# A change to a kernel

A Trainium2 kernel in raw Bass. Each change is traced through the code before it is run; then its result is given, and at the end why.

## The inputs

From the reference program:

~~~python
D_MODEL = 1024
BATCH = 1
SEQ = 1024
DEPTH = 1
N_META = 16
HG_HEADS = 8
HG_DK = 128
HG_DV = D_MODEL // HG_HEADS
HG_KWIDTH = HG_HEADS * HG_DK
HG_VWIDTH = HG_HEADS * HG_DV
CHUNK = 64
SUB = 16
POOL_WINDOWS = (2, 4, 8, 16)
POOL_GROUPS = len(POOL_WINDOWS)
POOL_WIDTH = D_MODEL
POOL_GDIM = POOL_WIDTH // POOL_GROUPS
EPS = 1e-6
IN_SIZES = (HG_KWIDTH, HG_KWIDTH, HG_VWIDTH, HG_VWIDTH, POOL_WIDTH, POOL_WIDTH, D_MODEL, D_MODEL)
IN_COLS = sum(IN_SIZES)
kernel_name = 'hybrid_hgrn2_pool_block'
_drawn_inputs = setup_inputs
def setup_inputs(seed: int = 0) -> dict:
    key = jax.random.key(seed)
    ks = jax.random.split(key, 13)
    nrm = jax.random.normal
    d = D_MODEL
    f32 = jnp.float32
    return {
        'x': nrm(ks[0], (BATCH, SEQ, d), f32),
        'meta_tokens': nrm(ks[1], (N_META, d), f32),
        'norm_w': 1.0 + 0.02 * nrm(ks[2], (DEPTH, d), f32),
        'w_in': nrm(ks[3], (DEPTH, d, IN_COLS), f32) * d ** -0.5,
        'b_in': 0.01 * nrm(ks[4], (DEPTH, IN_COLS), f32),
        'lb_logits': 0.1 * nrm(ks[5], (DEPTH + 1, HG_KWIDTH), f32),
        'hg_norm_w': 1.0 + 0.02 * nrm(ks[6], (DEPTH, HG_VWIDTH), f32),
        'pool_w': nrm(ks[7], (DEPTH, POOL_GROUPS, POOL_GDIM, POOL_GDIM), f32) * POOL_GDIM ** -0.5,
        'pool_scale': 1.0 + 0.02 * nrm(ks[8], (DEPTH, POOL_WIDTH), f32),
        'w_down_hg': nrm(ks[9], (DEPTH, HG_VWIDTH, d), f32) * HG_VWIDTH ** -0.5,
        'w_down_pool': nrm(ks[10], (DEPTH, POOL_WIDTH, d), f32) * POOL_WIDTH ** -0.5,
        'w_out': nrm(ks[11], (DEPTH, d, d), f32) * d ** -0.5,
        'final_norm_w': 1.0 + 0.02 * nrm(ks[12], (d,), f32),
    }
def setup_inputs(seed=0):
    import zlib
    import numpy as np
    out = dict(_drawn_inputs(seed))
    spreads = {}
    factors = {'meta_tokens': 4.583,
     'norm_w': 3.662,
     'b_in': 6.119,
     'hg_norm_w': 8.0,
     'pool_scale': 8.0,
     'final_norm_w': 2.89}
    for name, (base, spread) in spreads.items():
        noise = np.random.default_rng([zlib.crc32(name.encode()), seed]).standard_normal(out[name].shape)
        drawn = base * np.exp(spread * noise) if base else spread * noise
        out[name] = jnp.asarray(drawn.astype(out[name].dtype))
    for name, factor in factors.items():
        out[name] = (out[name] * factor).astype(out[name].dtype)
    return out
~~~

## The kernel

This version passes the check below. Parts that the changes do not touch are left out, as marked.

~~~python
from contextlib import ExitStack
import concourse.bass as bass
from concourse import mybir
ALU = mybir.AluOpType
ACT = mybir.ActivationFunctionType
AX = mybir.AxisListType
F32 = mybir.dt.float32
F32R = mybir.dt.float32r
U8 = mybir.dt.uint8
ds = bass.ds
P = 128
D = 1024
NK = D // P
SEQ = 1024
META = 16
L = META + SEQ
HEADS = 8
CHUNKS = SEQ // P
LEVELS = 7
HALF = 512
WINDOWS = (2, 4, 8, 16)
EPS = 1e-6
Q, F, V, G, U, PG, MH, MP = range(8)
WITH_META = ((0, 348), (348, 346), (694, 346))
# ... lines 25 to 30 stand in the diff
def stream_order():
    order = []
    for j in range(HEADS):
        order += [("in", 8 * F + j), ("in", 8 * V + j), ("in", 8 * Q + j)]
        if j:
# ... lines 36 to 49 left out
def first_unit(j):
    return 0 if isinstance(j, int) and j == 0 else j * 10 - 2
def first_block(j):
    return 0 if isinstance(j, int) and j == 0 else j * 4 - 1
class Steps:
    def __init__(self, eng, sem):
        self.eng, self.sem, self.base, self.n = eng, sem, 0, 0
    def mark(self, instruction):
        instruction.then_inc(self.sem, 1)
        self.n += 1
    def settle(self):
        self.eng.wait_ge(self.sem, self.base + self.n)
    def enter(self, i, i0, per):
        self.start = self.base + self.n
        self.base, self.n = (i - i0) * per + self.start, 0
    def leave(self, per, times):
        assert self.n == per, (self.n, per)
        self.base, self.n = self.start + per * times, 0
def hybrid_block(nc, x, meta, norm_w, wstream, pool_w, b_in, lb_logits, hg_norm_w, pool_scale, final_norm_w, out):
    names = ExitStack()
# ... lines 70 to 76 stand in the diff
            "state_done", "o_mm", "o_squared", "o_mean", "o_rstd", "o_normed", "o_tr", "a_done", "gate_done",
            "smp_stored0", "smp_stored1", "part_made", "part_stored0", "part_stored1",
            "pooled_done", "pgate_done", "pw_loaded", "pw_hi_done", "pw_lo_done", "c_done",
            "spill_loaded0", "spill_loaded1", "merged_done",
            "fnw_loaded", "xr_loaded0", "xr_loaded1", "z_done", "z_squared", "z_mean", "z_rstd",
            "row_done", "row_stored0", "row_stored1", "vec_step", "act_step",
        ]
        S = {n: names.enter_context(nc.semaphore(n)) for n in sem_names}
        here = [16512]
        def at(name, shape, dtype, offset=None):
            size = 4 if dtype != U8 else 1
            for n in shape[1:]:
                size *= n
            if offset is None:
                offset = here[0]
                here[0] += (size + 31) // 32 * 32
            return nc.alloc_sbuf_tensor_at(name, shape, dtype, offset=offset), offset
        h_hi, _ = at("h_hi", [P, NK, L], F32R)
        h_lo, _ = at("h_lo", [P, NK, L], F32R)
        a_hi, a_hi_at = at("a_hi", [P, NK, SEQ], F32R)
        a_lo, a_lo_at = at("a_lo", [P, NK, SEQ], F32R)
        raw, _ = at("raw", [P, 2, D], F32)
        w_hi, _ = at("w_hi", [P, 2, D], F32R)
        w_lo, _ = at("w_lo", [P, 2, D], F32R)
        bias, _ = at("bias", [P, 8, 8], F32)
        cur, _ = at("cur", [P, 3, 8], F32)
        lb, _ = at("lb", [P, HEADS], F32)
        one_minus_lb, _ = at("one_minus_lb", [P, HEADS], F32)
        hgw, _ = at("hgw", [P, HEADS], F32)
        psc, _ = at("psc", [P, NK], F32)
        logits, _ = at("logits", [P, 2, HEADS], F32)
        lexp, _ = at("lexp", [P, 2, HEADS], F32)
        lmax, _ = at("lmax", [P, HEADS], F32)
        x_ss, _ = at("x_ss", [P, 16], F32)
        x_ms, _ = at("x_ms", [P, 16], F32)
        x_rs, _ = at("x_rs", [P, 16], F32)
        o_ss, _ = at("o_ss", [P, CHUNKS], F32)
        o_ms, _ = at("o_ms", [P, CHUNKS], F32)
        o_rs, _ = at("o_rs", [P, CHUNKS], F32)
        minus_half, _ = at("minus_half", [P, 16], F32)
        ones, _ = at("ones", [P, 8], F32)
        ident, _ = at("ident", [P, P], F32)
        top = here[0]
        fg, _ = at("fg", [P, L], F32)
        sn, _ = at("sn", [P, L], F32)
        qr, _ = at("qr", [P, SEQ], F32)
        vt, _ = at("vt", [P, L], F32)
        gt, _ = at("gt", [P, SEQ], F32)
        gs, _ = at("gs", [P, HALF], F32)
        qt, _ = at("qt", [P, SEQ], F32)
        kt, _ = at("kt", [P, L], F32)
        tree, _ = at("tree", [P, L], F32)
        vv, _ = at("vv", [P, SEQ], F32)
        vm, _ = at("vm", [META, P], F32)
# ... lines 131 to 138 stand in the diff
        last = 4 * (NK - 1) * SEQ
        att, _ = at("att", [P, SEQ], F32, a_hi_at + last)
        ek, _ = at("ek", [P, SEQ], F32, a_lo_at + last)
        xin, _ = at("xin", [P, 3, D], F32, a_hi_at)
        nw, _ = at("nw", [P, D], F32, a_hi_at + 12288)
        hrow, _ = at("hrow", [P, 2, D], F32, a_hi_at + 16384)
        xsq, _ = at("xsq", [P, D], F32, a_hi_at + 24576)
        here[0] = top
        sm, _ = at("sm", [P, 2, HALF], F32)
        yb, _ = at("yb", [P, 2, HALF], F32)
        part, _ = at("part", [P, 2, HALF], F32)
        here[0] = top
        uu, _ = at("uu", [P, 2, L], F32)
        pool_a, _ = at("pool_a", [P, L], F32)
        pool_b, _ = at("pool_b", [P, L], F32)
        p_hi, _ = at("p_hi", [P, 2, SEQ], F32R)
        p_lo, _ = at("p_lo", [P, 2, SEQ], F32R)
        pg, _ = at("pg", [P, 2, SEQ], F32)
        pgs, _ = at("pgs", [P, HALF], F32)
        mx, _ = at("mx", [P, 2, HALF], F32)
        pw, _ = at("pw", [P, 512], F32)
        pw_hi, _ = at("pw_hi", [P, 512], F32R)
        pw_lo, _ = at("pw_lo", [P, 512], F32R)
# ... lines 162 to 164 left out
        sp_in, _ = at("sp_in", [P, 2, HALF], F32)
        pt_in, _ = at("pt_in", [P, 2, HALF], F32)
        mg, _ = at("mg", [P, 2, HALF], F32)
        wo0_hi, _ = at("wo0_hi", [P, NK, HALF], F32R)
        wo0_lo, _ = at("wo0_lo", [P, NK, HALF], F32R)
        assert here[0] <= 229368, here[0]
        zz, _ = at("zz", [P, CHUNKS, HALF], F32, a_hi_at + 16384)
        z1, _ = at("z1", [P, 2, HALF], F32, a_lo_at + 16384)
        xr, _ = at("xr", [P, 2, HALF], F32, a_lo_at + 20480)
        ob, _ = at("ob", [P, 2, HALF], F32, a_lo_at + 24576)
        fnw, _ = at("fnw", [P, D], F32, a_lo_at + 28672)
        row, _ = at("row", [P, 2, D], F32, yp_at)
        z_ss, _ = at("z_ss", [P, 2, CHUNKS], F32, yp_at + 8192)
        z_ms, _ = at("z_ms", [P, CHUNKS], F32, yp_at + 8320)
        z_rs, _ = at("z_rs", [P, CHUNKS], F32, yp_at + 8352)
        zsq, _ = at("zsq", [P, HALF], F32, yp_at + 8448)
        wo1_hi = a_hi[:, :, :].rearrange("p k t -> p (k t)")[:, 0:NK * HALF].rearrange("p (k n) -> p k n", k=NK)
        wo1_lo = a_lo[:, :, :].rearrange("p k t -> p (k t)")[:, 0:NK * HALF].rearrange("p (k n) -> p k n", k=NK)
        acc = [names.enter_context(nc.psum_tensor(f"acc{n}", [P, HALF], F32)) for n in range(4)]
        lev = names.enter_context(nc.psum_tensor("lev", [P, HALF], F32))
        misc = [names.enter_context(nc.psum_tensor(f"misc{n}", [P, HALF], F32)) for n in range(2)]
# ... lines 186 to 199 left out
        def level_view(t, m, h):
            return t.rearrange("p (b h j) -> p b h j", h=2, j=1 << m)[:, :, h, :]
# ... lines 202 to 210 left out
        def _(sp):
            sp.dma_start(xin[0:META, 0, :], meta[:, :]).then_inc(x_loaded[0], 16)
# ... lines 213 to 216 left out
            for i in range(3, CHUNKS + 1):
                sp.wait_ge(S["h_row"], i - 2)
# ... lines 219 to 229 left out
        def _(pool):
            steps = Steps(pool, S["pool_step"])
            steps.mark(pool.memset(ident[:, :], 0.0))
            steps.mark(pool.memset(minus_half[:, :], -0.5))
            steps.mark(pool.memset(ones[:, :], 1.0))
# ... lines 235 to 260 stand in the diff
            with pool.Fori(0, HEADS - 1) as r:
                o_rstd(r)
            def store_smp(n, u):
                for h in range(2):
                    pool.wait_ge(S["acc_read"], u + h + 1)
# ... lines 266 to 271 left out
            with pool.Fori(0, NK) as n:
                for h in range(2):
                    pool.wait_ge(S["part_made"], n * 2 + (h + 1))
                    pool.dma_start(part_dram[n, h], part[:, h, :]).then_inc(part_stored[h], 16)
            for h in range(2):
                pool.wait_ge(part_stored[h], 16 * NK)
                pool.wait_ge(smp_stored[h], 16 * NK)
# ... lines 279 to 282 left out
            pool.wait_ge(S["c_done"], 16)
# ... lines 284 to 288 left out
            with pool.Fori(1, NK) as n:
                for h in range(2):
                    pool.wait_ge(S["merged_done"], n * 2 + (h - 1))
                    load_spills(n, h)
            pool.wait_ge(S["acc_done"], U_OUT)
            pool.dma_start(fnw[:, :], final_norm_w[0:1, :].to_broadcast([P, D])).then_inc(S["fnw_loaded"], 16)
# ... lines 295 to 312 left out
        def _(act):
# ... lines 314 to 316 left out
            for dst, src in params:
                act.dma_start(dst, src).then_inc(S["params_loaded"], 16)
            act.dma_start(nw[:, :], norm_w[0:1, :].to_broadcast([P, D])).then_inc(S["norm_row_loaded"], 16)
            def split_hi(b, slot, free, dst=None, left=None):
                if left is not None:
                    act.wait_ge(S["acc_read"], left)
                act.wait_ge(raw_loaded[slot], b * 8 + (16 - 8 * slot))
                after(act, S["acc_done"], free)
                src = raw[:, slot, :] if dst is None else raw[:, slot, :].rearrange("p (k n) -> p k n", k=2)
                act.activation(w_hi[:, slot, :] if dst is None else dst, src, ACT.Copy).then_inc(S["w_hi_ready"], 1)
            def square_x(i):
                rows = tile_of(i)[0]
# ... lines 329 to 331 left out
                act.activation(xsq[0:rows, :], xin[0:rows, i % 3, :], ACT.Square,
                               accum_out=x_ss[0:rows, i:i + 1]).then_inc(S["x_squared"], 1)
            def h_high(i):
                rows, col = tile_of(i)
                act.wait_ge(S["h_tr"], i + 1)
                for q in range(2):
# ... lines 338 to 345 stand in the diff
            h_high(0)
            square_x(2)
            h_high(1)
# ... lines 349 to 356 stand in the diff
                    one = ds(m, 1) if not isinstance(m, int) else slice(m, m + 1)
                    steps.mark(act.activation(cur[:, row:row + 1, :], bias[:, one, :], ACT.Copy, scale=scale))
                copied(0, n, 1.0)
                if negate:
                    copied(1, n, -1.0)
                if before is not None:
                    copied(2, before, 1.0)
                steps.settle()
            def leave(u, bank, dst, n, func, part=None, row=0):
# ... lines 366 to 380 stand in the diff
            def leave_g(r, u, k):
                after(act, S["a_done"], r * 2)
                after(act, S["gate_done"], r * 2 + k)
                leave(u + 8 + k, BANKS10[8 + k], gt[:, k * HALF:(k + 1) * HALF], HALF, ACT.Identity, G, 2)
                act.activation(gs[:, :], acc[BANKS10[8 + k]][:, :], ACT.Sigmoid, bias=cur[:, 2, G:G + 1]) \
                    .then_inc(S["acc_read"], 1)
            def leave_gm(n, u, banks):
                act.wait_ge(S["acc_read"], u)
                biases(n, HEADS - 1)
                for h in range(2):
                    after(act, smp_stored[h], 16 * n)
                    leave(u + h, banks[h], gm[:, h, :], HALF, ACT.Sigmoid, MP) \
                        .then_inc(S["acc_read"], 1)
            def copy_v(r):
# ... lines 395 to 397 left out
                act.activation(vm[:, :], small[0:META, VM], ACT.Copy).then_inc(S["v_copied"], 1)
            def copy_k(r):
                act.wait_ge(S["k_tr"], r + 1)
                for q in range(2):
                    act.activation(ek[:, q * HALF:(q + 1) * HALF], misc[q][:, :], ACT.Copy)
                act.activation(km[:, :], small[0:META, KM], ACT.Copy).then_inc(S["k_copied"], 1)
            def square_o(r):
                act.wait_ge(S["o_mm"], r + 1)
                for q in range(2):
                    ins = act.activation(ek[:, q * HALF:(q + 1) * HALF], misc[q][:, :], ACT.Square)
# ... lines 408 to 420 stand in the diff
                split_hi(b + 1, 0, u, left=u)
# ... lines 422 to 431 stand in the diff
                leave_q(u, 1, BANKS10)
                split_hi(b + 4, 1, u + 8)
                leave_g(r, u, 0)
                square_o(r)
# ... lines 436 to 457 left out
            def mix_body(n, free):
# ... lines 459 to 461 left out
                for h in range(2):
                    after(act, S["part_made"], free + h)
                    leave(u + h, h, sm[:, h, :], HALF, ACT.Sigmoid, MH).then_inc(S["acc_read"], 1)
                split_hi(b + 2, 0, u + 2)
                for h in range(2):
                    leave(u + 2 + h, 2 + h, yb[:, h, :], HALF, ACT.Copy).then_inc(S["acc_read"], 1)
# ... lines 468 to 472 left out
            for h in range(2):
                act.wait_ge(part_stored[h], 16 * NK)
                act.wait_ge(smp_stored[h], 16 * NK)
            def pool_body(g):
# ... lines 477 to 480 left out
                for k in range(3):
                    c0, n = WITH_META[k]
                    leave(u + k, BANKS14[k], uu[:, 0, c0:c0 + n], n, ACT.Identity, U) \
                        .then_inc(S["acc_read"], 1)
                split_hi(b + 2, 0, u + 3)
                for k in range(3):
                    c0, n = WITH_META[k]
                    leave(u + 3 + k, BANKS14[3 + k], uu[:, 1, c0:c0 + n], n, ACT.Identity, U, 2) \
                        .then_inc(S["acc_read"], 1)
                split_hi(b + 3, 1, u + 6)
                act.wait_ge(S["pw_loaded"], g * 16 + 16)
                act.activation(pw_hi[:, :], pw[:, :], ACT.Copy).then_inc(S["pw_hi_done"], 1)
                after(act, S["c_done"], g * 4)
                for k in range(4):
# ... lines 495 to 500 left out
                    act.activation(pgs[:, :], acc[BANKS14[6 + k]][:, :], ACT.Sigmoid, bias=cur[:, row, PG:PG + 1]) \
                        .then_inc(S["acc_read"], 1)
                for k in range(4):
                    after(act, S["c_done"], g * 4 + (k - 1))
                    leave(u + 10 + k, BANKS14[10 + k], mx[:, k % 2, :], HALF, ACT.Copy).then_inc(S["acc_read"], 1)
# ... lines 506 to 510 left out
            act.wait_ge(S["c_done"], 16)
            def down_block(n, bank, split):
                split()
                for h in range(2):
                    after(act, S["merged_done"], n * 2 + (h - 1))
                    leave(n * 2 + (U_DOWN + h), bank + h, yp[:, h, :], HALF, ACT.Copy).then_inc(S["acc_read"], 1)
            down_block(0, 0, lambda: split_hi(BLK_DOWN + 1, 1, U_DOWN))
            down_block(1, 2, lambda: split_hi(BLK_DOWN + 2, 0, U_DOWN + 2))
            with act.Fori(1, NK // 2 - 1) as i:
# ... lines 520 to 530 stand in the diff
                if v:
                    act.wait_ge(S["z_squared"], v)
                src = zz[:, t, :] if n == 0 else z1[:, t % 2, :]
                act.activation(zsq[:, :], src, ACT.Square, accum_out=z_ss[:, n, t:t + 1]).then_inc(S["z_squared"], 1)
            for q in range(4):
                split_hi(BLK_OUT + 4 + q, q % 2, U_OUT, wo1_hi[:, 2 * q:2 * q + 2, :])
            act.wait_ge(S["merged_done"], 2 * NK)
            for v in range(2 * CHUNKS):
                after(act, S["z_done"], v - 1)
                leave(U_OUT + v, v % 4, ob[:, v % 2, :], HALF, ACT.Copy).then_inc(S["acc_read"], 1)
                if v:
                    square_z(v - 1)
            square_z(2 * CHUNKS - 1)
        @block.tensor
        def _(pe):
            def three(out_ap, lhs, rhs, first, final):
                pairs = ((lhs[0], rhs[0]), (lhs[0], rhs[1]), (lhs[1], rhs[0]))
# ... lines 548 to 558 stand in the diff
                if part == 1:
                    ins.then_inc(S["acc_done"], 1)
            def unit(u, bank, slot, rhs, cols):
                for part in range(2):
                    half_unit(u, bank, slot, rhs, cols, part)
            def weights(b):
                pe.wait_ge(S["w_lo_ready"], b + 1)
            def h_transposes(i):
                rows = tile_of(i)[0]
                pe.wait_ge(S["h_row"], i + 1)
                after(pe, S["h_lo_done"], i - 1)
                for k in range(NK):
                    o = (k % 4) * P
                    ins = pe.transpose(h_banks[i % 2][k // 4][:, o:o + rows], hrow[0:rows, i % 2, k * P:(k + 1) * P],
                                       ident[0:rows, 0:rows])
                ins.then_inc(S["h_tr"], 1)
            def v_transposes(r):
                pe.wait_ge(S["acc_read"], first_unit(r) + 6)
# ... lines 577 to 580 left out
                pe.transpose(small[0:META, VM], vt[:, 0:META], ident[:, :]).then_inc(S["v_tr"], 1)
            def diagonal(r):
                pe.wait_ge(S["prepared"], r + 1)
                pe.wait_ge(S["v_copied"], r + 1)
                for c in range(CHUNKS):
                    pe.matmul(small[:, c:c + 1], ek[:, c * P:(c + 1) * P], ones[:, 0:1], start=True, stop=True)
# ... lines 587 to 595 stand in the diff
                pe.wait_ge(S["level_done"], r * LEVELS + LEVELS)
                after(pe, S["a_done"], r * 2)
                for c in range(CHUNKS):
                    pe.transpose(misc[c // 4][:, (c % 4) * P:(c % 4 + 1) * P],
                                 kt[:, META + c * P:META + (c + 1) * P], ident[:, :])
                pe.transpose(small[0:META, KM], kt[:, 0:META], ident[:, :]).then_inc(S["k_tr"], 1)
            def k_times_v(r):
                pe.wait_ge(S["k_copied"], r + 1)
                pe.matmul(small[:, KVM], km[:, :], vm[:, :], start=True, stop=True)
                for c in range(CHUNKS - 1):
                    s = slice(c * P, (c + 1) * P)
                    ins = pe.matmul(misc[c // 4][:, (c % 4) * P:(c % 4 + 1) * P], ek[:, s], vv[:, s],
                                    start=True, stop=True)
                ins.then_inc(S["kv_mm"], 1)
            def outputs(r):
                pe.wait_ge(S["state_done"], r + 1)
                for c in range(CHUNKS):
# ... lines 613 to 615 left out
                    ins = pe.matmul(dst, att[:, s], vv[:, s], start=False, stop=True)
                ins.then_inc(S["o_mm"], 1)
            def o_transposes(r, v_next):
# ... lines 619 to 621 left out
                for c in range(CHUNKS):
                    ins = pe.transpose(misc[c // 4][:, (c % 4) * P:(c % 4 + 1) * P], on[:, c * P:(c + 1) * P],
                                       ident[:, :])
                ins.then_inc(S["o_tr"], 1)
# ... lines 626 to 636 stand in the diff
                elif pos == 16:
                    k_times_v(r)
                elif pos == 18:
                    outputs(r)
# ... lines 641 to 655 stand in the diff
                    for k, c in enumerate(cols):
                        for part in range(2):
                            stage(2 * (u0 + k) + part, j - 1, o_before)
                            if k == 0 and part == 0:
                                weights(b + blk)
# ... lines 661 to 685 left out
            with pe.Fori(0, 4) as g:
# ... lines 687 to 693 left out
                for k in range(4):
                    o, c0 = k // 2, (k % 2) * HALF
                    pe.wait_ge(S["acc_read"], u + (8 + k))
                    for i in range(2):
                        w = slice(i * 256 + o * P, i * 256 + (o + 1) * P)
# ... lines 699 to 718 stand in the diff
        @block.vector
# ... lines 720 to 731 stand in the diff
                dve.tensor_scalar(x_ms[0:rows, i:i + 1], x_ss[0:rows, i:i + 1], 1.0 / D, EPS, ALU.mult, ALU.add) \
                    .then_inc(S["x_mean"], 1)
            def h_row(i):
                rows = tile_of(i)[0]
                dve.wait_ge(S["x_rstd"], i + 1)
                after(dve, S["h_tr"], i - 1)
                dve.scalar_tensor_tensor(hrow[0:rows, i % 2, :], xin[0:rows, i % 3, :], x_rs[0:rows, i:i + 1],
                                         nw[0:rows, :], ALU.mult, ALU.mult).then_inc(S["h_row"], 1)
            def h_low(i):
                rows, col = tile_of(i)
                dve.wait_ge(S["h_hi_done"], i + 1)
                for q in range(2):
                    src = h_banks[i % 2][q][:, :].rearrange("p (k t) -> p k t", k=4)[:, :, 0:rows]
                    ks, ts = slice(4 * q, 4 * q + 4), slice(col, col + rows)
                    ins = dve.tensor_tensor(h_lo[:, ks, ts], src, h_hi[:, ks, ts].bitcast(F32), ALU.subtract)
                ins.then_inc(S["h_lo_done"], 1)
            def split_lo(b, slot, dst=None, hi=None):
                dve.wait_ge(S["w_hi_ready"], b + 1)
                src = raw[:, slot, :]
                if dst is None:
                    dst, hi = w_lo[:, slot, :], w_hi[:, slot, :]
                else:
                    src = src.rearrange("p (k n) -> p k n", k=2)
# ... lines 755 to 772 stand in the diff
            steps.mark(dve.reciprocal(lmax[:, :], lmax[:, :]))
            steps.settle()
# ... lines 775 to 786 stand in the diff
            def diagonal():
                data = small[:, 0:CHUNKS].rearrange("p (c o) -> p c o", o=1).to_broadcast([P, CHUNKS, P])
                keep = dmask[:, :].rearrange("p (o t) -> p o t", o=1).to_broadcast([P, CHUNKS, P])
                steps.mark(dve.copy_predicated(att[:, :].rearrange("p (c t) -> p c t", t=P), keep, data))
            def level(r, m):
                now, x0 = tree_at(m)
                up, _ = tree_at(m + 1)
                pairs = now if m <= 3 else now[:, x0:]
                pairs = pairs.rearrange("p (b h) -> p b h", h=2)
                dve.wait_ge(S["level_mm"], r * LEVELS + m + 1)
                steps.mark(dve.tensor_tensor(up, pairs[:, :, 0], pairs[:, :, 1], ALU.mult))
                j = 1 << m
                if m == 0:
                    diagonal()
                    steps.settle()
                keys = kt[:, :] if m <= 3 else kt[:, META:L]
# ... lines 803 to 811 stand in the diff
                    .then_inc(S["level_done"], 1)
                steps.settle()
            def states(r):
                dve.wait_ge(S["kv_mm"], r + 1)
                decay, _ = tree_at(LEVELS)
                steps.mark(dve.tensor_copy(st[:, 0:P], small[:, KVM]))
                for c in range(CHUNKS - 1):
                    steps.settle()
                    ins = dve.scalar_tensor_tensor(st[:, (c + 1) * P:(c + 2) * P], st[:, c * P:(c + 1) * P],
# ... lines 821 to 824 left out
                ins.then_inc(S["state_done"], 1)
            def normalise_o(r):
# ... lines 827 to 831 left out
                for q in range(2):
                    rs = o_rs[:, 4 * q:4 * q + 4].rearrange("p (c o) -> p c o", o=1).to_broadcast([P, 4, P])
                    ins = dve.tensor_tensor(on[:, q * HALF:(q + 1) * HALF].rearrange("p (c d) -> p c d", d=P),
                                            misc[q][:, :].rearrange("p (c d) -> p c d", d=P), rs, ALU.mult)
                ins.then_inc(S["o_normed"], 1)
            def gate(r, u, k):
                dve.wait_ge(S["acc_read"], u + (9 + k))
# ... lines 839 to 841 left out
            def gated_o(r):
                dve.wait_ge(S["gate_done"], r * 2 + 2)
                dve.wait_ge(S["o_tr"], r + 1)
                for q in range(2):
# ... lines 846 to 850 left out
                    dve.tensor_tensor(a_hi[:, ds(r, 1), s], o, g, ALU.mult)
                    steps.mark(dve.tensor_tensor(pr, o, g, ALU.mult))
                    steps.settle()
                    dve.tensor_tensor(a_lo[:, ds(r, 1), s], pr, a_hi[:, ds(r, 1), s].bitcast(F32), ALU.subtract) \
# ... lines 855 to 860 stand in the diff
                split_lo(b + 1, 0)
                level(r, 0)
                if o_before:
                    gated_o(r - 1)
                level(r, 1)
                level(r, 2)
                split_lo(b + 2, 1)
                level(r, 3)
                level(r, 4)
                level(r, 5)
# ... lines 871 to 881 stand in the diff
                head_body(j, True)
            steps.leave(PER_HEAD, HEADS - 2)
            r, u, b = HEADS - 1, first_unit(HEADS), first_block(HEADS)
            prepare(r)
            split_lo(b + 1, 0)
# ... lines 887 to 906 left out
            def mix_body(n, stored):
# ... lines 908 to 910 left out
                for h in range(2):
                    dve.wait_ge(S["acc_read"], u + (3 + h))
                    after(dve, part_stored[h], stored)
                    dve.tensor_tensor(part[:, h, :], sm[:, h, :], yb[:, h, :], ALU.mult).then_inc(S["part_made"], 1)
# ... lines 915 to 917 left out
            def pooled(g, k, u):
                w, src = WINDOWS[g], uu[:, k, :]
                dve.wait_ge(S["acc_read"], u + 3 * (k + 1))
# ... lines 921 to 936 left out
            def pool_gate(g, k, u):
                dve.wait_ge(S["acc_read"], u + 7 + k)
# ... lines 939 to 942 left out
            for g in range(4):
# ... lines 944 to 958 left out
                for k in range(4):
                    n, s = 2 * g + k // 2, slice((k % 2) * HALF, (k % 2 + 1) * HALF)
                    dve.wait_ge(S["acc_read"], u + 11 + k)
# ... lines 962 to 967 left out
                    dve.tensor_tensor(a_lo[:, n, s], tmp, a_hi[:, n, s].bitcast(F32), ALU.subtract) \
                        .then_inc(S["c_done"], 1)
            def merge(n, h):
                dve.wait_ge(S["acc_read"], n * 2 + (U_DOWN + h + 1))
                dve.wait_ge(spill_loaded[h], n * 32 + 32)
                s = slice(META + h * HALF, META + (h + 1) * HALF)
                one, hh = ds(n, 1), slice(h, h + 1)
                steps.mark(dve.tensor_tensor(mg[:, hh, :], yp[:, hh, :], sp_in[:, hh, :], ALU.mult))
                steps.settle()
                dve.tensor_tensor(h_hi[:, one, s], mg[:, hh, :], pt_in[:, hh, :], ALU.add)
                steps.mark(dve.tensor_tensor(mg[:, hh, :], mg[:, hh, :], pt_in[:, hh, :], ALU.add))
                steps.settle()
                dve.tensor_tensor(h_lo[:, one, s], mg[:, hh, :], h_hi[:, one, s].bitcast(F32), ALU.subtract) \
                    .then_inc(S["merged_done"], 1)
            PER_PAIR = 8
            with dve.Fori(0, NK // 2 - 1) as i:
                steps.enter(i, 0, PER_PAIR)
                for s in range(2):
                    split_lo(i * 2 + (BLK_DOWN + s + 1), 1 - s)
                    for h in range(2):
# ... lines 988 to 1000 stand in the diff
            def z_of(v):
                n, t = divmod(v, CHUNKS)
                return zz[:, t, :] if n == 0 else z1[:, t % 2, :]
            def add_residual(v):
                dve.wait_ge(S["acc_read"], U_OUT + v + 1)
# ... lines 1006 to 1008 left out
            def finish_rows(t):
# ... lines 1010 to 1017 left out
                for n in range(2):
                    s = slice(n * HALF, (n + 1) * HALF)
                    ins = dve.scalar_tensor_tensor(row[:, t % 2, s], z_of(n * CHUNKS + t), z_rs[:, one], fnw[:, s],
                                                   ALU.mult, ALU.mult)
                ins.then_inc(S["row_done"], 1)
# ... lines 1023 to 1062 left out
~~~

## The check

Each version is built for the chip and then run in the instruction-level simulator with its race detector on. The run must end, and the outputs must be finite and agree with the reference within bounds. A version can fail by a data race, a semaphore race, a deadlock, NaN or inf, wrong values, a read of memory that it has not written, or a refusal by the build. The simulator fills memory that was never written with NaN and refuses most reads of bytes that still belong to an earlier tile.

## Change 1, to the kernel above

~~~diff
--- before.py
+++ after.py
@@ -25,6 +25,7 @@
 NO_META = ((META, HALF), (META + HALF, HALF))
 BLK_TAIL, BLK_MIX, BLK_POOL, BLK_DOWN, BLK_OUT, BLKS = 36, 40, 56, 72, 80, 88
 U_TAIL, U_MIX, U_POOL, U_DOWN, U_OUT, UNITS = 88, 96, 128, 184, 200, 216
+LEVEL_AT = (2, 4, 7, 9, 10, 12, 13)
 BANKS8 = (0, 1, 2, 3, 0, 1, 2, 3)
 BANKS10 = (0, 1, 2, 0, 1, 2, 0, 1, 2, 3)
 BANKS14 = (0, 1, 2, 3, 0, 1, 2, 3, 0, 1, 2, 0, 1, 3)
@@ -70,7 +71,7 @@
     with names:
         sem_names = [
             "params_loaded", "norm_row_loaded", "x_loaded0", "x_loaded1", "x_loaded2", "raw_loaded0", "raw_loaded1",
-            "lb_shifted", "lb_exp", "consts_made", "masks_made", "pool_step",
+            "lb_shifted", "lb_exp", "consts_made", "masks_made", "masks_spread", "pool_step",
             "x_squared", "x_mean", "x_rstd", "h_row", "h_tr", "h_hi_done", "h_lo_done",
             "w_hi_ready", "w_lo_ready", "acc_done", "acc_read",
             "prepared", "v_tr", "v_copied", "level_mm", "level_done", "k_tr", "k_copied", "kv_mm",
@@ -131,8 +132,9 @@
         km, _ = at("km", [META, P], F32)
         st, st_at = at("st", [P, SEQ], F32)
         on, _ = at("on", [P, SEQ], F32, st_at)
-        prod, _ = at("prod", [P, HALF], F32)
-        mask, _ = at("mask", [P, LEVELS, HALF], U8)
+        prod, prod_at = at("prod", [P, HALF], F32)
+        mask1, _ = at("mask1", [P, LEVELS - 1, 64], F32, prod_at)
+        mask, _ = at("mask", [P, LEVELS - 1, HALF], U8)
         dmask, _ = at("dmask", [P, P], U8)
         gm, _ = at("gm", [P, 2, HALF], F32)
         assert here[0] <= 229368, here[0]
@@ -235,26 +237,27 @@
             steps.settle()
             pool.affine_select(out=ident[:, :], in_=ident[:, :], compare_op=ALU.not_equal, fill=1.0, base=0,
                                pattern=[[-1, P]], channel_multiplier=1).then_inc(S["consts_made"], 1)
+            steps.mark(pool.memset(mask1[:, :, :], 1.0))
+            steps.settle()
+            for m in range(LEVELS - 1):
+                w, per = 2 << m, 64 >> m
+                view = mask1[:, m, :].rearrange("p (b j) -> p b j", b=per)
+                steps.mark(pool.affine_select(out=view, in_=view, compare_op=ALU.is_ge, fill=0.0, base=0,
+                                              pattern=[[-w, per], [0, 1 << m]], channel_multiplier=1))
+            steps.settle()
+            for m in range(LEVELS - 1):
+                w, per = 2 << m, 64 >> m
+                view = mask1[:, m, :].rearrange("p (b j) -> p b j", b=per)
+                steps.mark(pool.affine_select(out=view, in_=view, compare_op=ALU.is_ge, fill=0.0, base=(1 << m) - 1,
+                                              pattern=[[w, per], [0, 1 << m]], channel_multiplier=-1))
+            steps.settle()
+            pool.wait_ge(S["consts_made"], 1)
+            pool.tensor_copy(dmask[:, :], ident[:, :]).then_inc(S["masks_made"], 1)
             for i in range(CHUNKS + 1):
                 rows = tile_of(i)[0]
                 pool.wait_ge(S["x_mean"], i + 1)
                 pool.tensor_tensor(x_rs[0:rows, i:i + 1], x_ms[0:rows, i:i + 1], minus_half[0:rows, 0:1],
                                    ALU.pow).then_inc(S["x_rstd"], 1)
-            pool.wait_ge(S["consts_made"], 1)
-            pool.tensor_copy(dmask[:, :], ident[:, :]).then_inc(S["masks_made"], 1)
-            for m in range(LEVELS):
-                w, per = 2 << m, 64 >> m
-                steps.mark(pool.memset(prod[:, :], 1.0))
-                steps.settle()
-                view = prod[:, :].rearrange("p (c b j) -> p c b j", c=CHUNKS, b=per)
-                steps.mark(pool.affine_select(out=view, in_=view, compare_op=ALU.is_ge, fill=0.0, base=0,
-                                              pattern=[[0, CHUNKS], [-w, per], [0, 1 << m]], channel_multiplier=1))
-                steps.settle()
-                steps.mark(pool.affine_select(out=view, in_=view, compare_op=ALU.is_ge, fill=0.0, base=(1 << m) - 1,
-                                              pattern=[[0, CHUNKS], [w, per], [0, 1 << m]], channel_multiplier=-1))
-                steps.settle()
-                pool.tensor_copy(mask[:, m, :], prod[:, :]).then_inc(S["masks_made"], 1)
-                pool.wait_ge(S["masks_made"], m + 2)
             def o_rstd(r):
                 pool.wait_ge(S["o_mean"], r + 1)
                 pool.tensor_tensor(o_rs[:, :], o_ms[:, :], minus_half[:, 0:CHUNKS], ALU.pow).then_inc(S["o_rstd"], 1)
@@ -338,8 +341,6 @@
                     src = h_banks[i % 2][q][:, :].rearrange("p (k t) -> p k t", k=4)[:, :, 0:rows]
                     ins = act.activation(h_hi[:, 4 * q:4 * q + 4, col:col + rows], src, ACT.Copy)
                 ins.then_inc(S["h_hi_done"], 1)
-            act.wait_ge(S["lb_shifted"], 1)
-            act.activation(lexp[:, :, :], lexp[:, :, :], ACT.Exp).then_inc(S["lb_exp"], 1)
             square_x(0)
             split_hi(0, 0, 0)
             square_x(1)
@@ -349,8 +350,8 @@
             split_hi(1, 1, 0)
             for i in range(3, CHUNKS + 1):
                 square_x(i)
-                h_high(i - 1)
-            h_high(CHUNKS)
+                if i < CHUNKS:
+                    h_high(i - 1)
             act.wait_ge(S["params_loaded"], 64)
             def biases(n, before=None, negate=False):
                 def copied(row, m, scale):
@@ -366,15 +367,14 @@
                 act.wait_ge(S["acc_done"], u + 1)
                 b = 0.0 if part is None else cur[:, row, part:part + 1]
                 return act.activation(dst, acc[bank][:, 0:n], func, bias=b)
-            def leave_f(u, k):
+            def leave_f(u, k, bank):
                 c0, n = WITH_META[k]
-                leave(u + k, BANKS10[k], fg[:, c0:c0 + n], n, ACT.Sigmoid, F)
-                act.activation(sn[:, c0:c0 + n], acc[BANKS10[k]][:, 0:n], ACT.Sigmoid, bias=cur[:, 1, F:F + 1],
+                leave(u, bank, fg[:, c0:c0 + n], n, ACT.Sigmoid, F)
+                act.activation(sn[:, c0:c0 + n], acc[bank][:, 0:n], ACT.Sigmoid, bias=cur[:, 1, F:F + 1],
                                scale=-1.0).then_inc(S["acc_read"], 1)
-            def leave_v(u, k, banks):
+            def leave_v(u, k, bank):
                 c0, n = WITH_META[k]
-                leave(u + 3 + k, banks[3 + k], vt[:, c0:c0 + n], n, ACT.Identity, V) \
-                    .then_inc(S["acc_read"], 1)
+                leave(u, bank, vt[:, c0:c0 + n], n, ACT.Identity, V).then_inc(S["acc_read"], 1)
             def leave_q(u, k, banks):
                 leave(u + 6 + k, banks[6 + k], qr[:, k * HALF:(k + 1) * HALF], HALF, ACT.Identity, Q) \
                     .then_inc(S["acc_read"], 1)
@@ -408,13 +408,21 @@
                 ins.then_inc(S["o_squared"], 1)
             biases(0, negate=True)
             for k in range(3):
-                leave_f(0, k)
-            split_hi(2, 0, 3)
-            for k in range(3):
-                leave_v(0, k, BANKS8)
+                leave_f(2 * k, k, BANKS8[2 * k])
+                leave_v(2 * k + 1, k, BANKS8[2 * k + 1])
+                if k == 0:
+                    h_high(CHUNKS - 1)
+                    h_high(CHUNKS)
+                    act.wait_ge(S["lb_shifted"], 1)
+                    act.activation(lexp[:, :, :], lexp[:, :, :], ACT.Exp).then_inc(S["lb_exp"], 1)
+            split_hi(2, 0, 5)
             split_hi(3, 1, 6)
             for k in range(2):
                 leave_q(0, k, BANKS8)
+            act.wait_ge(S["masks_made"], 1)
+            src = mask1[:, :, :].rearrange("p m (o t) -> p m o t", o=1).to_broadcast([P, LEVELS - 1, CHUNKS, 64])
+            act.activation(mask[:, :, :].rearrange("p m (c t) -> p m c t", c=CHUNKS), src, ACT.Copy) \
+                .then_inc(S["masks_spread"], 1)
             def head_body(j):
                 r, u, b = j - 1, first_unit(j), first_block(j)
                 copy_v(r)
@@ -422,10 +430,10 @@
                 biases(j, r, negate=True)
                 act.wait_ge(S["level_done"], r * LEVELS + 1)
                 for k in range(3):
-                    leave_f(u, k)
+                    leave_f(u + k, k, BANKS10[k])
                 split_hi(b + 2, 1, u + 3)
                 for k in range(3):
-                    leave_v(u, k, BANKS10)
+                    leave_v(u + 3 + k, k, BANKS10[3 + k])
                 split_hi(b + 3, 0, u + 6)
                 leave_q(u, 0, BANKS10)
                 copy_k(r)
@@ -520,11 +528,17 @@
                 for s in range(2):
                     down_block(i * 2 + s, 2 * s,
                                lambda: split_hi(i * 2 + (BLK_DOWN + s + 1), 1 - s, i * 4 + (U_DOWN + 2 * s)))
-            down_block(NK - 2, 0, lambda: split_hi(BLK_OUT - 1, 1, U_OUT - 4))
-            def split_out():
-                for q in range(4):
-                    split_hi(BLK_OUT + q, q % 2, 0, wo0_hi[:, 2 * q:2 * q + 2, :])
-            down_block(NK - 1, 2, split_out)
+            def split_out(q):
+                split_hi(BLK_OUT + q, q % 2, 0, wo0_hi[:, 2 * q:2 * q + 2, :])
+            def split_last():
+                split_hi(BLK_OUT - 1, 1, U_OUT - 4)
+                split_out(0)
+                split_out(1)
+            def split_rest():
+                split_out(2)
+                split_out(3)
+            down_block(NK - 2, 0, split_last)
+            down_block(NK - 1, 2, split_rest)
             def square_z(v):
                 n, t = divmod(v, CHUNKS)
                 act.wait_ge(S["z_done"], v + 1)
@@ -548,11 +562,13 @@
                 for n, (a, b) in enumerate(pairs):
                     ins = pe.matmul(out_ap, a, b, start=first and n == 0, stop=final and n == 2)
                 return ins
-            def half_unit(u, bank, slot, rhs, cols, part):
+            def half_unit(u, bank, slot, rhs, cols, part, late=None):
                 c0, n = cols
                 if part == 0:
                     after(pe, S["acc_read"], u - 2)
                 for k in range(4 * part, 4 * part + 4):
+                    if late is not None and k == late[0]:
+                        pe.wait_ge(late[1], late[2])
                     w = slice(k * P, (k + 1) * P)
                     ins = three(acc[bank][:, 0:n], (w_hi[:, slot, w], w_lo[:, slot, w]),
                                 (rhs[0][:, k, c0:c0 + n], rhs[1][:, k, c0:c0 + n]), k == 0, k == NK - 1)
@@ -587,9 +603,10 @@
             def level(r, m):
                 if m:
                     pe.wait_ge(S["level_done"], r * LEVELS + m)
+                rows = P if m < LEVELS - 1 else P // 2
                 for c in range(CHUNKS):
                     q = level_view(qt[:, c * P:(c + 1) * P], m, 1)
-                    ins = pe.matmul(lev[:, c * 64:(c + 1) * 64], kt[:, META + c * P:META + (c + 1) * P], q,
+                    ins = pe.matmul(lev[0:rows, c * 64:(c + 1) * 64], kt[:, META + c * P:META + c * P + rows], q,
                                     start=True, stop=True)
                 ins.then_inc(S["level_mm"], 1)
             def k_transposes(r):
@@ -626,11 +643,11 @@
             def stage(pos, r, o_before):
                 if pos == 0:
                     v_transposes(r)
-                elif pos in (1, 3, 5, 7, 9, 11, 13):
-                    if pos == 1:
+                elif pos in LEVEL_AT:
+                    if pos == LEVEL_AT[0]:
                         diagonal(r)
-                    level(r, pos // 2)
-                elif pos == 2 and o_before:
+                    level(r, LEVEL_AT.index(pos))
+                elif pos == 3 and o_before:
                     o_transposes(r - 1, True)
                 elif pos == 15:
                     k_transposes(r)
@@ -641,15 +658,17 @@
             hs, aa = (h_hi, h_lo), (a_hi, a_lo)
             head_blocks = ((0, WITH_META), (3, WITH_META), (6, NO_META), (8, NO_META))
             pe.wait_ge(S["consts_made"], 1)
-            for blk, (u0, cols) in enumerate(head_blocks[:3]):
-                for k, c in enumerate(cols):
-                    if blk == 0:
-                        for i in ((0, 1, 2, 3), (4, 5, 6), (7, 8))[k]:
-                            h_transposes(i)
-                        pe.wait_ge(S["h_lo_done"], (4, 7, 9)[k])
+            for k, cols in enumerate(WITH_META):
+                for i in ((0, 1, 2, 3), (4, 5, 6), (7, 8))[k]:
+                    h_transposes(i)
+                pe.wait_ge(S["h_lo_done"], (4, 7, 9)[k])
+                for blk in range(2):
                     if k == 0:
                         weights(blk)
-                    unit(u0 + k, BANKS8[u0 + k], blk % 2, hs, c)
+                    unit(2 * k + blk, BANKS8[2 * k + blk], blk, hs, cols)
+            weights(2)
+            for k, cols in enumerate(NO_META):
+                unit(6 + k, BANKS8[6 + k], 0, hs, cols)
             def head_body(j, o_before):
                 u, b = first_unit(j), first_block(j)
                 for blk, (u0, cols) in enumerate(head_blocks):
@@ -699,20 +718,25 @@
                         ins = three(acc[BANKS14[10 + k]][:, :], (pw_hi[:, w], pw_lo[:, w]),
                                     (p_hi[:, i, c0:c0 + HALF], p_lo[:, i, c0:c0 + HALF]), i == 0, i == 1)
                     ins.then_inc(S["acc_done"], 1)
-            pe.wait_ge(S["c_done"], 16)
+            pe.wait_ge(S["c_done"], 12)
             with pe.Fori(0, NK // 2) as i:
                 for s in range(2):
                     weights(i * 2 + (BLK_DOWN + s))
                     for h in range(2):
-                        unit(i * 4 + (U_DOWN + 2 * s + h), 2 * s + h, s, aa, (h * HALF, HALF))
-            pe.wait_ge(S["merged_done"], 2 * NK)
+                        for part in range(2):
+                            half_unit(i * 4 + (U_DOWN + 2 * s + h), 2 * s + h, s, aa, (h * HALF, HALF), part,
+                                      (6, S["c_done"], 16))
+            pe.wait_ge(S["merged_done"], 2 * NK - 2)
             for n, wo in enumerate(((wo0_hi, wo0_lo), (wo1_hi, wo1_lo))):
-                weights(BLK_OUT + 4 * n + 3)
                 for t in range(CHUNKS):
                     v = n * CHUNKS + t
                     pe.wait_ge(S["acc_read"], U_OUT + v - 2)
                     s = slice(META + t * P, META + (t + 1) * P)
                     for k in range(NK):
+                        if t == 0 and k % 2 == 0:
+                            weights(BLK_OUT + 4 * n + k // 2)
+                        if v in (0, 4) and k == NK - 1:
+                            pe.wait_ge(S["merged_done"], 2 * NK - 1 + v // 4)
                         ins = three(acc[v % 4][:, :], (h_hi[:, k, s], h_lo[:, k, s]), (wo[0][:, k, :], wo[1][:, k, :]),
                                     k == 0, k == NK - 1)
                     ins.then_inc(S["acc_done"], 1)
@@ -720,12 +744,6 @@
         def _(dve):
             steps = Steps(dve, S["vec_step"])
             steps.mark(dve.memset(att[:, :], 0.0))
-            dve.wait_ge(S["params_loaded"], 64)
-            steps.mark(dve.tensor_tensor(lmax[:, :], logits[:, 0, :], logits[:, 1, :], ALU.max))
-            steps.settle()
-            for n in range(2):
-                ins = dve.tensor_tensor(lexp[:, n, :], logits[:, n, :], lmax[:, :], ALU.subtract)
-            ins.then_inc(S["lb_shifted"], 1)
             def x_mean(i):
                 rows = tile_of(i)[0]
                 dve.wait_ge(S["x_squared"], i + 1)
@@ -755,18 +773,23 @@
                 dve.tensor_tensor(dst, src, hi.bitcast(F32), ALU.subtract).then_inc(S["w_lo_ready"], 1)
             x_mean(0)
             dve.wait_ge(S["norm_row_loaded"], 16)
-            h_row(0)
-            x_mean(1)
-            h_row(1)
-            split_lo(0, 0)
-            h_low(0)
-            for i in range(2, CHUNKS + 1):
-                x_mean(i)
+            for i in range(CHUNKS + 1):
                 h_row(i)
-                h_low(i - 1)
+                if i < CHUNKS:
+                    x_mean(i + 1)
+                if i == 1:
+                    split_lo(0, 0)
+                if i:
+                    h_low(i - 1)
                 if i == 3:
                     split_lo(1, 1)
             h_low(CHUNKS)
+            dve.wait_ge(S["params_loaded"], 64)
+            steps.mark(dve.tensor_tensor(lmax[:, :], logits[:, 0, :], logits[:, 1, :], ALU.max))
+            steps.settle()
+            for n in range(2):
+                ins = dve.tensor_tensor(lexp[:, n, :], logits[:, n, :], lmax[:, :], ALU.subtract)
+            ins.then_inc(S["lb_shifted"], 1)
             dve.wait_ge(S["lb_exp"], 1)
             steps.mark(dve.tensor_tensor(lmax[:, :], lexp[:, 0, :], lexp[:, 1, :], ALU.add))
             steps.settle()
@@ -775,12 +798,13 @@
             steps.mark(dve.tensor_tensor(lb[:, :], lexp[:, 0, :], lmax[:, :], ALU.mult))
             steps.settle()
             steps.mark(dve.tensor_scalar(one_minus_lb[:, :], lb[:, :], -1.0, 1.0, ALU.mult, ALU.add))
-            dve.wait_ge(S["masks_made"], LEVELS + 1)
-            def prepare(r):
-                dve.wait_ge(S["acc_read"], first_unit(r) + 8)
+            def prepare_gates(r, u):
+                dve.wait_ge(S["acc_read"], u)
                 one = ds(r, 1)
                 steps.mark(dve.tensor_scalar(kt[:, :], sn[:, :], one_minus_lb[:, one], None, ALU.mult))
                 steps.mark(dve.tensor_scalar(fg[:, :], fg[:, :], one_minus_lb[:, one], lb[:, one], ALU.mult, ALU.add))
+            def prepare(r):
+                dve.wait_ge(S["acc_read"], first_unit(r) + 8)
                 steps.settle()
                 steps.mark(dve.tensor_tensor(ek[:, :], qr[:, :], kt[:, META:L], ALU.mult))
                 dve.tensor_tensor(qt[:, :], qr[:, :], fg[:, META:L], ALU.mult).then_inc(S["prepared"], 1)
@@ -803,9 +827,12 @@
                 nb = (L if m <= 3 else SEQ) >> (m + 1)
                 ks = level_view(keys, m, 0)
                 dve.tensor_tensor(ks, ks, pairs[:, :, 1:2].to_broadcast([P, nb, j]), ALU.mult)
-                steps.mark(dve.copy_predicated(level_view(att[:, :], m, 1),
-                                               mask[:, m, :].rearrange("p (b j) -> p b j", j=j),
-                                               lev[:, :].rearrange("p (b j) -> p b j", j=j)))
+                a, p = level_view(att[:, :], m, 1), lev[:, :].rearrange("p (b j) -> p b j", j=j)
+                if m < LEVELS - 1:
+                    keep = mask[:, m, :].rearrange("p (b j) -> p b j", j=j)
+                    steps.mark(dve.copy_predicated(a, keep, p))
+                else:
+                    steps.mark(dve.tensor_copy(a[0:P // 2], p[0:P // 2]))
                 queries = now[:, x0:].rearrange("p (b h) -> p b h", h=2)
                 qs = level_view(qt[:, :], m, 1)
                 dve.tensor_tensor(qs, qs, queries[:, :, 0:1].to_broadcast([P, SEQ >> (m + 1), j]), ALU.mult) \
@@ -855,6 +882,7 @@
                         .then_inc(S["a_done"], 1)
             split_lo(2, 0)
             split_lo(3, 1)
+            prepare_gates(0, 6)
             def head_body(j, o_before):
                 r, u, b = j - 1, first_unit(j), first_block(j)
                 prepare(r)
@@ -871,11 +899,13 @@
                 split_lo(b + 3, 0)
                 level(r, 6)
                 states(r)
+                prepare_gates(j, u + 3)
                 split_lo(b + 4, 1)
                 gate(r, u, 0)
                 normalise_o(r)
                 gate(r, u, 1)
             PER_HEAD = 3 + 1 + 2 * LEVELS + (CHUNKS - 1) + 1 + 2
+            dve.wait_ge(S["masks_spread"], 1)
             head_body(1, False)
             with dve.Fori(2, HEADS) as j:
                 steps.enter(j, 2, PER_HEAD)
@@ -988,13 +1018,12 @@
                         merge(i * 2 + s, h)
             steps.leave(PER_PAIR, NK // 2 - 1)
             split_lo(BLK_OUT - 1, 1)
-            for h in range(2):
-                merge(NK - 2, h)
-            for q in range(4):
-                ks = slice(2 * q, 2 * q + 2)
-                split_lo(BLK_OUT + q, q % 2, wo0_lo[:, ks, :], wo0_hi[:, ks, :])
-            for h in range(2):
-                merge(NK - 1, h)
+            for n in range(NK - 2, NK):
+                for q in range(2 * (n - NK + 2), 2 * (n - NK + 3)):
+                    ks = slice(2 * q, 2 * q + 2)
+                    split_lo(BLK_OUT + q, q % 2, wo0_lo[:, ks, :], wo0_hi[:, ks, :])
+                for h in range(2):
+                    merge(n, h)
             for q in range(4):
                 ks = slice(2 * q, 2 * q + 2)
                 split_lo(BLK_OUT + 4 + q, q % 2, wo1_lo[:, ks, :], wo1_hi[:, ks, :])
~~~

### Trace

1. The hunks, in order.
 - `LEVEL_AT` added; semaphore `masks_spread` added.
 - `mask1` [P,6,64] F32 placed over `prod`; `mask` shrinks to 6 levels.
 - Pool: masks built in `mask1` ahead of the `x_rs` loop; `masks_made` now reaches 1.
 - ACT: the Exp of `lexp`, `h_high(7)` and `h_high(8)` move behind the first two leaves; head 0 units interleave F and V; ACT spreads `mask1` to `mask`; output weight splits are regrouped.
 - PE: `half_unit` gains `late`; level 6 uses 64 rows; stage positions change; head 0 reordered; `c_done` and `merged_done` waits loosened.
 - DVE: the `lb` chain moves after `h_low(8)`; `prepare` is split into `prepare_gates` and `prepare`; level 6 uses `tensor_copy`; final splits and merges interleave.

2. Does `mask1` collide with `prod`? It takes 6·64·4 = 1536 bytes of 2048. The memset covers all of it, and `settle` stands before and after each select group. `dmask` is copied after the last settle and increments `masks_made`; ACT waits for 1, reads `mask1`, and increments `masks_spread`. DVE executes `dve.wait_ge(S["masks_spread"], 1)` before `head_body(1, False)`. The printed scratch use of the old masks is gone, and head 1 skips `gated_o`. Ordered.

3. Are the mask values the same? For m=0, per=64 and j=1; for m=5, per=2, w=64, j=32. The pattern is the old one without the zero-step chunk dimension, which the ACT broadcast over 8 chunks restores. Level 6 formerly kept rows 0..63; now PE writes `lev[0:64]` and DVE copies `a[0:P // 2]` from `p[0:P // 2]`. Unwritten lev rows are not read. Equal.

4. Start-up order: can `h_high(7)` after leaves 0 and 1 stall? The ACT loop still issues `h_high(2)`..`h_high(6)`. Units 0 and 1 need h_lo_done 4 and w_lo_ready 2. DVE trip i=3 gives `split_lo(1, 1)`, trip i=4 gives `h_low(3)`. Transposes 4..6 follow. At i=7, `x_mean(8)` needs `square_x(8)`, which follows `h_high(6)`, needing h_tr 7; transpose 6 needs h_row 7 and h_lo_done 5, both past. Units 2 and 3 need h_lo_done 7 and at most acc_read 1. Transposes 7 and 8 then run, ACT copies them, and `h_low(8)` completes. No cycle. The definition of `h_banks` is left out, so its banks cannot be compared with acc[3].

5. Head 0 slots: F units are 0, 2, 4 and V units 1, 3, 5, on banks 0,1,2,3,0,1. `split_hi(2, 0, 5)` waits for unit 4, the last user of slot 0; `split_hi(3, 1, 6)` waits for unit 5. Unit 4 waits acc_read 2 and bank 0 needs 1. Safe.

6. Now the DVE `lb` chain. The writer is `steps.mark(dve.tensor_scalar(one_minus_lb[:, :], lb[:, :], -1.0, 1.0, ...))`, with no settle after it. The next DVE work is `split_lo(2, 0)`, `split_lo(3, 1)`, then `prepare_gates(0, 6)`, whose first instruction after the wait reads `one_minus_lb[:, one]` as a scalar operand. Does some wait in between imply that the write is complete?

7. The waits are w_hi_ready 3, w_hi_ready 4 and acc_read 6. acc_read 6 comes from `leave_v(5, ...)`; unit 5 needs h_lo_done 9 and weights 0 and 1, all before the `lb` chain. ACT also waits lb_shifted, which is earlier as well. w_hi_ready 3 and 4 come from splits that wait acc_done 5 and 6 and raw loads. The SP lines that gate raw reloads are left out, but blocks 2 and 3 would have to wait for something DVE does after `one_minus_lb`; its first later increment is w_lo_ready 3, the use of block 2 itself, so block 2 cannot wait for it, and reuse of slot 1 by block 3 needs only block 1's split, w_lo_ready 2.

8. What ordered the old read? Old `prepare(0)` waited acc_read 8. Unit 6 needs `weights(2)`, i.e. w_lo_ready 3, incremented by `split_lo(2, 0)`, which DVE issues after `one_minus_lb`. So acc_read 7 and 8 carried the write's completion back. The new wait stops at 6, one short of that chain. The settle moved into `prepare`, after the reads.

9. Does same-engine order suffice? The Trainium skill's VectorE page says the drain does not make a same-engine read-after-write safe and that the compiler treats one as needing a semaphore. It also reports that one intervening DVE operation removed the measured stale read, and here two splits intervene. That is a silicon observation, not a semaphore edge. In the kernel, `pool.wait_ge(S["consts_made"], 1)` guarded Pool's own `ident` write behind nine intervening operations, and `square_z` waits z_squared only to rewrite its own `zsq`. The detector is therefore expected to want an edge, and none exists. `lb` itself is settled before `one_minus_lb` is computed.

10. Later heads: `prepare_gates(j, u + 3)` follows `states(r)`, whose kv_mm wait implies the `kt` transposes were copied. ACT's three F leaves give u+3. The marks are settled in the next `prepare`. Marks per head: 1 in `prepare` plus 2 in gates, still 3 in `PER_HEAD`. No fault.

11. Stage positions: level 0 at 2, level 1 at 4, level 2 at 7, levels 3 and 4 at 9 and 10, 5 and 6 at 12 and 13. `weights(b+2)` at position 12 needs `split_lo(b + 2, 1)`, after level 2. Position 13 needs level 5 done, which precedes `split_lo(b + 3, 0)`. Position 15 needs level 6, already multiplied at 13. The main loop advances. The tail's splits are left out, so its interleaving is not settled here.

12. Down phase: c_done 12 covers a_hi blocks 0..5 (g=0..2), and k=6 waits 16. Unit 184 on bank 0 waits acc_read 182, covering unit 181. Closed.

13. Output phase: merged_done 14 covers k 0..6. v=0 at k=7 waits 15 (tokens 0..511), v=4 waits 16. Weights are waited per pair of k. ACT splits 79, 80, 81 before the n=6 leaves; DVE does the same splits before `merge(6)`. Then 82 and 83 before n=7. No cycle.

14. Weighing: the unordered read of `one_minus_lb` in `prepare_gates(0, 6)` has no edge on any schedule and comes before head 1. Values would probably be right in time, so a lenient treatment of same-engine order is the main route to a pass. The unseen tail ranks second. The forecast is a reported data race on `one_minus_lb`.

Verdict before the run: it fails with a data race (chance of passing: 33 in 100).

### Result

The version failed with a data race.

~~~text
RaceCondition: Single-core race (core 0)
READ(one_minus_lb_59) without proper synchronization with prior op WRITE(one_minus_lb_59) which is DVE instruction #46, but this READ is only synchronized with DVE instructions through #45.
Prior Instruction I-4128 : DVE TensorScalarPtr wait:S[vec_step]>=5 out=[dt.float32@one_minus_lb_59_set:[[8, 128], [1, 8]]] in=[dt.float32@lb_58_set:[[8, 128], [1, 8]], -1, 1] op0=AluOpType.mult reverse0=False op1=AluOpType.add reverse1=False apply_transpose=False is_tensor_scalar_addr=False is_scalar_tensor_tensor=False is_tensor_tensor_scan=False negate_second_output=False  update:S[vec_step]++1
Current Instruction I-4134 : DVE TensorScalarPtr wait:S[acc_read]>=6 out=[dt.float32@kt_81_set:[[1040, 128], [1, 1040]]] in=[dt.float32@sn_75_set:[[1040, 128], [1, 1040]], dt.float32@one_minus_lb_59_set:[[8, 128], [1, 1]]] op0=AluOpType.mult reverse0=False op1=AluOpType.bypass reverse1=False apply_transpose=False is_tensor_scalar_addr=False is_scalar_tensor_tensor=False is_tensor_tensor_scan=False negate_second_output=False  update:S[vec_step]++1
~~~

## Trying a fix

Steps 6 to 9 found it: DVE instruction #46, I-4128, is the sixth `vec_step` mark; reader I-4134 waits only for acc_read 6, leaving DVE known through #45. A settle before `prepare_gates(0, 6)` must supply the sixth count; later heads already settle after this write.

~~~diff
--- before.py
+++ after.py
@@ -883,4 +883,5 @@
             split_lo(2, 0)
             split_lo(3, 1)
+            steps.settle()
             prepare_gates(0, 6)
             def head_body(j, o_before):
~~~

The settle makes DVE wait for `vec_step` 6, which the write of `one_minus_lb` itself raises, so both gate instructions are ordered after it and no cycle arises. It adds no mark, so `PER_HEAD` and the loop bases stay right. What remains is what the first fault may have hidden: the unprinted `h_banks` against bank 3 at start-up, and the left-out tail under the new stage positions. A pass is more likely than not. Chance of passing: 80 in 100.

The patched version passed the check.

The run confirms that an edge on `vec_step` before `prepare_gates(0, 6)` is enough for the check; the patched version was not run on a chip. The settle cures the fault: it waits for the sixth mark, the write itself, and leaves the early gates where the change put them. It gives up only the chance to start them before that mark arrives.

## Why change 1 failed

The rule, from the message, is that on DVE a read on the same engine also needs a wait that its operand's write feeds, or an explicit drain. Before the change the wait for `acc_read` 8 was such a wait, by way of `split_lo(2, 0)`; the wait for 6 is not. With two splits between write and read, stale data on a chip is unlikely, and this was not run.

The trace in hindsight. Steps 6 to 8 decided it: the missing settle, the wait for 6 that no later DVE increment feeds, and the old wait for 8 that one did.

One remark is false: step 8 says that the settle moved into `prepare`, but it already stood there, after the two gate instructions, before the change. The conclusion of step 8 does not rest on it. Step 9 only expected that the checker wants an edge despite two intervening splits; the result settles that it does, for the simulator only.

Step 7 rested on an inference about left-out SP lines, and the message bears out its conclusion. Step 4 on `h_banks` and step 11 on the tail were left open for want of printed lines; the pass of the patched version closes both for the simulator. No second fault showed.

To carry over. When a read is hoisted to an earlier semaphore value, check whether that value is still produced downstream of the operand's last write, even a write on the same engine. If it is not, look for another wait between the two that the write feeds, such as a settle.
